# A change to a kernel

A Trainium2 kernel in raw Bass. Each change is traced through the code before it is run; then its result is given, and at the end why.

## The inputs

From the reference program:

~~~python
D_MODEL = 2048
BATCH = 1
SEQ = 256
DEPTH = 1
MEM_LEN = 256
EPS = 1e-6
D_FF = 5504
MLA_HEADS = 8
MLA_NOPE = 128
MLA_ROPE = 64
MLA_QK = MLA_NOPE + MLA_ROPE
MLA_V = 128
MLA_Q_RANK = 512
MLA_KV_RANK = 256
ROPE_BASE = 10000.0
Q_BLOCK = 128
HG_HEADS = 8
HG_DK = 128
HG_DV = 128
HG_CHUNK = 64
MLA_WIDTH = MLA_HEADS * MLA_V
HG_WIDTH = HG_HEADS * HG_DV
MIX_WIDTH = MLA_WIDTH + HG_WIDTH
HG_KW = HG_HEADS * HG_DK
IN_SIZES = (MLA_Q_RANK, MLA_KV_RANK, MLA_ROPE, HG_KW, HG_KW, HG_WIDTH, HG_WIDTH)
IN_COLS = int(sum(IN_SIZES))
IN_SPLITS = [int(v) for v in np.cumsum(IN_SIZES)[:-1]]
MEM_HEADS = 4
MEM_HD = 128
MEM_WIDTH = MEM_HEADS * MEM_HD
kernel_name = "hymba_mla_hgrn2_macaron_layer"
~~~

The reference program's inputs, by name, type and shape:

~~~text
x: float32 [1, 256, 2048]
mem: float32 [1, 256, 2048]
positions: int32 [1, 256]
ffn1_norm: float32 [1, 2048]
ffn1_w_gate: float32 [1, 2048, 5504]
ffn1_w_up: float32 [1, 2048, 5504]
ffn1_w_down: float32 [1, 5504, 2048]
mix_norm: float32 [1, 2048]
w_in: float32 [1, 2048, 4928]
mla_q_a_norm: float32 [1, 512]
mla_w_q_up: float32 [1, 512, 1536]
mla_kv_a_norm: float32 [1, 256]
mla_w_kv_up: float32 [1, 256, 2048]
mla_q_norm: float32 [1, 192]
mla_k_norm: float32 [1, 192]
mla_out_norm: float32 [1, 1024]
hg_lb_logits: float32 [2, 1024]
hg_out_norm: float32 [1, 128]
w_out: float32 [1, 2048, 2048]
xattn_norm: float32 [1, 2048]
mem_norm: float32 [1, 2048]
xattn_w_q: float32 [1, 2048, 512]
xattn_w_kv: float32 [1, 2048, 1024]
xattn_q_norm: float32 [1, 128]
xattn_k_norm: float32 [1, 128]
xattn_w_o: float32 [1, 512, 2048]
ffn2_norm: float32 [1, 2048]
ffn2_w_gate: float32 [1, 2048, 5504]
ffn2_w_up: float32 [1, 2048, 5504]
ffn2_w_down: float32 [1, 5504, 2048]
~~~

## The kernel

This version passes the check below. Parts that the changes do not touch are left out, as marked.

~~~python
# ... lines 1 to 4 stand in the diff
F32 = mybir.dt.float32
F32R = mybir.dt.float32r
I32 = mybir.dt.int32
U8 = mybir.dt.uint8
ALU = mybir.AluOpType
ACT = mybir.ActivationFunctionType
AX = mybir.AxisListType.X
P = 128
NW = 512
RAW = 6
SPLIT = 3
WARM = 14
EPS = 1e-6
RH = 32
HALF = P // 2
LEVELS = 8
# ... lines 21 to 31 left out
    def wait(self):
        if self.n:
            self.eng.wait_ge(self.sem, self.n)
# ... lines 35 to 38 left out
def halves(tiles):
    n = (tiles + 1) // 2
    return (0, n), (n, tiles)
def piece(t, s, k0, k1, width):
# ... lines 43 to 48 stand in the diff
    return ap.unsqueeze(1).broadcast_to([ap.shape[0], n, ap.shape[1]])
def uppers(ap, level):
    return ap.rearrange("p (n u m) -> p n u m", u=2, m=2 ** (level - 1))[:, :, 1, :]
def layer(nc, a, out):
    SEQ, D = a["x"].shape[1:]
    MEM = a["mem"].shape[1]
    FF = a["ffn1_w_gate"].shape[2]
    TT, MT = SEQ // P, MEM // P
    KD, DB = D // P, D // NW
    FT, FA = FF // P, 24
    HALVES = ((0, FA), (FA, FT - FA))
    ROPE = 2 * RH
    QR = a["mla_q_a_norm"].shape[1] // P
    KR = a["mla_kv_a_norm"].shape[1] // P
    QK = a["mla_q_norm"].shape[1]
    AH = a["mla_w_q_up"].shape[2] // QK
    HG = a["hg_lb_logits"].shape[1] // P
    HH = HG // 2
    XH = a["xattn_w_o"].shape[1] // P
    SCALE, X_SCALE = float(QK) ** -0.5, float(P) ** -0.5
    ctx = ExitStack()
    with ctx:
        def sb(name, shape, dt=F32):
            return ctx.enter_context(nc.sbuf_tensor(name, shape, dt))
        def sem(name):
            return ctx.enter_context(nc.semaphore(name))
        x = sb("x_res", [P, TT, D])
        w_hi = sb("w_hi", [P, SPLIT, 4 * NW], F32R)
        stage = sb("stage", [P, 2 * TT, NW])
# ... lines 78 to 85 stand in the diff
        bound = sb("bound", [P, 2, HG])
        sums = sb("sums", [P, 82])
        rsq = sb("rsq", [P, 82])
        half = sb("minus_half", [P, 16])
        smax = sb("score_max", [P, 4, 4])
        ssum = sb("score_sum", [P, 4, 4])
        srec = sb("score_rec", [P, 4, 4])
        KB = 1024
        ring = -(-nc.sbuf_base // 64) * 64
# ... lines 95 to 100 stand in the diff
        def at(name, kb, shape, dt=F32):
            n = 4
            for v in shape[1:]:
                n *= v
            assert kb * KB + n <= slab_bytes, name
            return nc.alloc_sbuf_tensor_at(name, shape, dt, offset=base + int(kb * KB))
        hT_hi = at("hT_hi", 0, [P, KD, SEQ], F32R)
        hT_lo = at("hT_lo", 16, [P, KD, SEQ], F32R)
# ... lines 109 to 112 left out
        A0 = 32
        actT_hi = at("actT_hi", A0, [P, FA, SEQ], F32R)
        actT_lo = at("actT_lo", A0 + 24, [P, FA, SEQ], F32R)
# ... lines 116 to 121 left out
        turns = at("turns", A0 + 66, [P, 2, TT * RH])
# ... lines 123 to 154 left out
        memv = at("memv", A0 + 20, [P, MT, XH * P])
        xqT = at("xqT", A0 + 24, [P, XH, SEQ])
        x_probT = at("x_probT", A0 + 28, [P, 2, TT, 4 * P])
# ... lines 158 to 163 stand in the diff
        tr = ctx.enter_context(nc.psum_tensor("tr", [P, 2, NW], F32))
        small = ctx.enter_context(nc.psum_tensor("small", [P, 2, NW], F32))
        loaded = [sem(f"raw_loaded{s}") for s in range(RAW)]
        hi_done = sem("hi_done")
        lo_done = sem("lo_done")
        slot_used = sem("slot_used")
        acc_taken = [sem("acc_taken0"), sem("acc_taken1")]
        tr_ready = [sem("tr_ready0"), sem("tr_ready1")]
        tr_taken = [sem("tr_taken0"), sem("tr_taken1")]
        t_hi = sem("turned_hi")
        small_ready = [sem("small_ready0"), sem("small_ready1")]
        small_taken = [sem("small_taken0"), sem("small_taken1")]
# ... lines 176 to 183 left out
        out_done = sem("out_done")
        named = {}
        def ev(name):
            if name not in named:
                named[name] = sem(name)
            return named[name]
# ... lines 190 to 192 left out
        col, N_ROWS = {}, 0
# ... lines 194 to 204 left out
        def cols(t, name, i=0, n=None):
            c = at_col[name] + i
            return t[:, c:c + (NORMS[name][0] if n is None else n)]
        slots, blocks, groups, splits, fills = {}, {}, {}, {}, {}
        count = {}
        def number(table, name, n=1):
            table[name] = count.get(id(table), 0)
            count[id(table)] = table[name] + n
        def number_ffn(f):
            for h in range(2):
                pairs = -(-HALVES[h][1] // 4)
                number(slots, (f, "up", h), 8 * pairs)
                number(blocks, (f, "up", h), 2 * pairs)
                number(groups, (f, "up", h), pairs)
                number(splits, (f, "up", h), pairs)
                number(slots, (f, "down", h), len(down_tiles(HALVES[h][1])) * DB)
                number(blocks, (f, "down", h), DB)
                if h == 1 and f == 1:
                    number(groups, (f, "down", h), DB)
                    number(splits, (f, "down", h), DB)
# ... lines 225 to 240 left out
        for n, parts in (("cat_hg", 2), ("qn", 2), ("qp", 1), ("kn", 2), ("kp", 1)):
# ... lines 242 to 263 left out
        number(splits, "xo")
        number(slots, "w_o", DB)
# ... lines 266 to 273 stand in the diff
        ENTRY = {"x2": ((1, "down", 1), "mix_norm"), "x3": ("x_out", "xattn_norm"), "x4": ("x_o", "ffn2_norm")}
        LAST_BLOCK = {"x2": blocks[1, "down", 1] + DB - 1, "x3": blocks["w_out"] + DB - 1, "x4": blocks["w_o"] + DB - 1}
# ... lines 276 to 283 left out
        block = ctx.enter_context(nc.Block())
        @block.sync
        def _(sp):
            def load(c, rep, src, tiles, width):
                c += rep
                if c >= RAW:
                    sp.wait_ge(slot_used, 2 * (c - RAW + 1))
                dst = raw[:, c % RAW, 0:tiles * spacing(width)].rearrange("p (k n) -> p k n", k=tiles)[:, :, 0:width]
# ... lines 292 to 301 stand in the diff
                                load(c + 4 * b + s, rep, rows_of(w, 4 * s, 4, cols), 4, width)
                    if f == 1 and h == 0:
# ... lines 304 to 312 left out
                    cd = slots[f, "down", h]
# ... lines 314 to 373 left out
            for n, w in (("mem_k", a["xattn_w_k"]), ("xq", a["xattn_w_q"][0]), ("mem_v", a["xattn_w_v"])):
                for s in range(4):
                    load(slots[n] + s, 0, rows_of(w, 4 * s, 4, slice(0, NW)), 4, NW)
            for j in range(DB):
# ... lines 378 to 391 stand in the diff
            def norm(name, factor=None):
                n, width = NORMS[name]
# ... lines 394 to 464 left out
            pool.sem_inc(ev("q_turned"), 1)
# ... lines 466 to 471 left out
        def _(act):
            done = Done(act, act_done)
            flat_stage = stage[:].rearrange("p a b -> p (a b)")
            def hi(c, rep, tiles, width):
                c += rep
                for i, (k0, k1) in enumerate(halves(tiles)):
# ... lines 478 to 484 stand in the diff
            def turned_hi(dst, tile0, g, rep, gain=None, tiles=4, same=False):
                for b in range(2):
                    m0, n = b * -(-tiles // 2), (-(-tiles // 2), tiles // 2)[b]
                    act.wait_ge(tr_ready[b], g + rep + 1)
# ... lines 489 to 491 left out
                    else:
                        for m in range(n):
                            k = tile0 + m0 + m
                            ins = nc.scalar.activation(dst[:, k, :], tr[:, b, m * SEQ:(m + 1) * SEQ], ACT.Copy,
                                                       scale=gains[:, gain + k:gain + k + 1])
# ... lines 497 to 512 left out
            def take(B, c_end, dst, func, scale, width=NW):
                act.wait_ge(slot_used, 2 * c_end)
                for t in range(TT):
                    ins = nc.scalar.activation(dst(t), acc[:, B % 2, t, 0:width], func, scale=scale[:, t:t + 1])
                ins.then_inc(acc_taken[B % 2], 1)
            def entry(name, s):
                key, gain = ENTRY[name]
                if s == 2:
                    turned_hi(hT_hi, 4 * (DB - 1), groups[key] + DB - 1, 0, gain=col[gain])
                if s == 3:
# ... lines 523 to 531 stand in the diff
                        first = f == 1 and h == 0 and not prev
                        for s in range(6):
                            if first and s < 4:
# ... lines 535 to 546 left out
                        if prev:
                            act.wait_ge(acc_taken[(b0 + 1) % 2], (b0 + 1) // 2 + k + i)
                        elif h == 0:
                            act.wait_ge(ev("rsq_" + name), 1)
                        act.wait_ge(slot_used, 2 * (c + rep + 4))
                        for t in range(TT):
                            ins = nc.scalar.activation(gate[:, t, 0:width], acc[:, b0 % 2, t, 0:width], ACT.Silu, scale=cols(rsq, name, t, 1))
# ... lines 554 to 561 stand in the diff
                    if tiles % 4:
                        last = full
                        pair(0, full, (tiles % 4) * P)
                    cd = slots[f, "down", h]
                    ns = down_tiles(tiles)
# ... lines 567 to 794 left out
            def x_exps(p):
# ... lines 796 to 804 left out
                for t in range(TT):
                    act.wait_ge(small_taken[t], fills["xattn"] + p + 1)
                act.sem_inc(ev("x_exps"), 1)
            def x_prob_turned(p):
                for t in range(TT):
                    act.wait_ge(tr_ready[t], groups["x_prob"] + p + 1)
                    nc.scalar.activation(x_probT[:, p, t, :], tr[:, t, :], ACT.Copy).then_inc(tr_taken[t], 1)
# ... lines 812 to 815 left out
            act.wait_ge(slot_used, 2 * (slots["mem_v"] + 4))
            nc.scalar.activation(memv[:, 0, :], acc[:, blocks["mem_v"] % 2, 0, :], ACT.Copy, scale=cols(rsq, "mem", 0, 1)).then_inc(ev("memv_taken"), 1)
            x_prob_turned(1)
# ... lines 819 to 824 stand in the diff
            hi(slots[2, "up", 0], 0, 4, NW)
            turned_hi(hT_hi, 8, groups["x_o"] + 2, 0, gain=col["ffn2_norm"])
            ffn(2, "x4")
        @block.vector
        def _(dve):
# ... lines 830 to 832 left out
            def lo(c, rep, tiles, width):
                c += rep
                for i, (k0, k1) in enumerate(halves(tiles)):
                    dve.wait_ge(hi_done, 2 * c + i + 1)
                    v.tensor_tensor(piece(w_lo, c % RAW, k0, k1, width), piece(raw, c % RAW, k0, k1, width),
                                    piece(w_hi, c % SPLIT, k0, k1, width).bitcast(F32), ALU.subtract).then_inc(lo_done, 1)
            def turned_lo(dst_hi, dst, tile0, g, rep, h, hrep, gain=None, tiles=4, same=False):
                for b in range(2):
# ... lines 841 to 853 left out
                    ins.then_inc(tr_taken[b], 1)
            def add_block(B, c_end, j, factor):
                dve.wait_ge(slot_used, 2 * c_end)
# ... lines 857 to 859 left out
                ins.then_inc(acc_taken[B % 2], 1)
            def entry(name, s, c):
                key, gain = ENTRY[name]
                if s == 1:
# ... lines 864 to 872 stand in the diff
                        dve.wait_ge(slot_used, 2 * (c0 + 8 * k + 8 + 8 * i))
                        dve.wait_ge(acc_taken[b0 % 2], b0 // 2 + k + 1 + i)
# ... lines 875 to 877 left out
                        ins.then_inc(acc_taken[B % 2], 1)
                    def pair(i, k, width=NW):
                        c, rep, prev = c0 + 8 * k, 8 * i, k > 0
                        first = f == 1 and h == 0 and not prev
                        for s in range(8):
# ... lines 883 to 888 left out
                            if prev and s == 3:
                                turned_lo(actT_hi, actT_lo, 4 * (i + k - 1), g0 + k - 1, i, h0 + k - 1, i)
                            if not prev and h == 1 and s == 1:
# ... lines 892 to 898 stand in the diff
                    if tiles % 4:
                        width, last = (tiles % 4) * P, full
                        pair(0, full, width)
                    cd, bd = slots[f, "down", h], blocks[f, "down", h]
                    ns = down_tiles(tiles)
# ... lines 904 to 1263 left out
            for p in range(XH // 2):
                for t in range(TT):
                    dve.wait_ge(small_ready[t], fills["xattn"] + XH // 2 + p + 1)
                    v.tensor_tensor(xo[:, t, 2 * p * P:2 * (p + 1) * P].rearrange("p (h c) -> p h c", h=2),
                                    small[:, t, 0:2 * P].rearrange("p (h c) -> p h c", h=2), over(srec[:, p, 2 * t:2 * t + 2], P),
                                    ALU.mult).then_inc(small_taken[t], 1)
# ... lines 1270 to 1273 left out
            for j in range(DB - 1):
                add_block(blocks["w_o"] + j, slots["w_o"] + j + 1, j, 1.0)
                if j > 0:
                    x_o_lo(j - 1)
# ... lines 1278 to 1287 stand in the diff
            mm = nc.tensor.matmul
            def turn(g, rep, srcs):
                for b in range(2):
                    if g:
                        pe.wait_ge(tr_taken[b], g + rep)
                    for n, s in enumerate(srcs[b]):
                        ins = nc.tensor.transpose(tr[:, b, n * P:(n + 1) * P], s, ident[:])
                    ins.then_inc(tr_ready[b], 1)
# ... lines 1296 to 1303 left out
            def slot(c, rep, B, lhs_hi, lhs_lo, k0, tiles, width, first, last, off=0, full=None, signal=True, pieces=None, part=None):
                c += rep
                full = full or spacing(width)
                mid = (tiles + 1) // 2
                for kk in range(*(part or (0, tiles))):
                    if pieces is not first_piece and kk in (0, mid):
                        pe.wait_ge(lo_done, 2 * c + (kk == mid) + 1)
                    if pieces is not None:
                        pieces(kk)
                    w0 = kk * full + off
                    wh, wl = w_hi[:, c % SPLIT, w0:w0 + width], w_lo[:, c % RAW, w0:w0 + width]
                    for t in range(TT):
                        dst = acc[:, B % 2, t, 0:width]
                        xh = lhs_hi[:, k0 + kk, t * P:(t + 1) * P]
                        xl = lhs_lo[:, k0 + kk, t * P:(t + 1) * P]
                        mm(dst, xh, wh, start=first and kk == 0, stop=False)
                        mm(dst, xl, wh, start=False, stop=False)
                        ins = mm(dst, xh, wl, start=False, stop=last and kk == tiles - 1)
# ... lines 1322 to 1337 stand in the diff
            def stands(B):
                pe.wait_ge(acc_taken[B % 2], B // 2 + 1)
            def split_stands(g):
                for b in range(2):
                    pe.wait_ge(tr_taken[b], g + 1)
# ... lines 1343 to 1349 left out
            def fill(f, b):
                if f:
# ... lines 1352 to 1358 stand in the diff
                        for b in range(2):
                            B = b0 + b
                            free(B, k, i)
                            for s in range(4):
# ... lines 1363 to 1367 left out
                                if prev and b == 0 and s == 1:
                                    if f == 1 and h == 0:
                                        pe.wait_ge(ident_in, 16)
                                    pe.wait_ge(acc_taken[(b0 + 1) % 2], (b0 + 1) // 2 + k + i)
                                    turn_features(g0 + k - 1, i, of(nat))
# ... lines 1373 to 1378 stand in the diff
                    if tiles % 4:
                        last = full
                        pair(0, full, (tiles % 4) * P)
                    cd, bd = slots[f, "down", h], blocks[f, "down", h]
                    ns = down_tiles(tiles)
                    for j in range(DB):
                        B = bd + j
                        free(B)
                        k = 0
# ... lines 1388 to 1398 stand in the diff
                                turn_features(g0 + last, 0, of(nat), tiles - 4 * last)
                            if j > 0 and s == 2 and h == 1 and f == 1:
# ... lines 1401 to 1665 left out
    level_mask = np.zeros((P, LEVELS, P), np.int32)
# ... lines 1667 to 1669 left out
    causal = np.zeros((P, 2 * P), np.float32)
# ... lines 1671 to 1703 left out
~~~

## The check

Each version is built for the chip and then run in the instruction-level simulator with its race detector on. The run must end, and the outputs must be finite and agree with the reference within bounds. A version can fail by a data race, a semaphore race, a deadlock, NaN or inf, wrong values, a read of memory that it has not written, or a refusal by the build. The simulator fills memory that was never written with NaN and refuses most reads of bytes that still belong to an earlier tile.

## Change 1, to the kernel above

~~~diff
--- before.py
+++ after.py
@@ -1,4 +1,5 @@
 from contextlib import ExitStack
+from dataclasses import dataclass, field
 import numpy as np
 import concourse.bass as bass
 from concourse import mybir
@@ -43,6 +44,33 @@
     w = spacing(width)
     ap = t[:, s, k0 * w:k1 * w]
     return ap if width == w else ap.rearrange("p (k n) -> p k n", n=w)[:, :, 0:width]
+PLAIN_PARTS = {n: halves(n) for n in range(2, 5)}
+RAW_PARTS = ((0, 1), (2, 4))
+MADE_PARTS = ((0, 2), (2, 4))
+@dataclass
+class Duo:
+    up: bool
+    half: int
+    block: int
+    width: int
+    units: list
+    plains: list
+    raws: list = field(default_factory=list)
+    firsts: list = field(default_factory=list)
+    seconds: list = field(default_factory=list)
+    def place(self, c):
+        for n in range(max(len(self.units), len(self.plains))):
+            if n < len(self.units):
+                self.raws.append(c)
+                c += 2
+            if n < len(self.plains):
+                self.firsts.append(c)
+                c += 1
+        for n in range(len(self.plains)):
+            self.seconds.append(c)
+            c += 1
+        self.end = c
+        return c
 def over(ap, n):
     return ap.unsqueeze(2).broadcast_to([ap.shape[0], ap.shape[1], n])
 def under(ap, n):
@@ -78,8 +106,6 @@
         gate, nat = stage[:, 0:TT, :], stage[:, TT:2 * TT, :]
         ident = sb("ident", [P, P])
         gains = sb("gains", [P, 116])
-        level_mask = sb("level_mask", [P, LEVELS, P], U8)
-        causal = sb("causal", [P, SEQ])
         one = sb("one", [P, 1])
         cs = sb("cos_sin", [P, 2, TT, RH])
         pe_gain = sb("pe_gain", [P, 2, ROPE])
@@ -95,6 +121,11 @@
         sb("ring_fence", [P, (RAW * 8 * KB + ring - nc.sbuf_base) // 4])
         raw = nc.alloc_sbuf_tensor_at("w_raw", [P, RAW, 4 * NW], F32, offset=ring)
         w_lo = nc.alloc_sbuf_tensor_at("w_lo", [P, RAW, 4 * NW], F32R, offset=ring)
+        late = -(-nc.sbuf_base // 64) * 64
+        sb("late_fence", [P, (2 * KB + late - nc.sbuf_base) // 4])
+        level_mask = nc.alloc_sbuf_tensor_at("level_mask", [P, LEVELS, P], U8, offset=late)
+        causal = nc.alloc_sbuf_tensor_at("causal", [P, SEQ], F32, offset=late + KB)
+        flat_1 = nc.alloc_sbuf_tensor_at("flat_1", [P, 2, SEQ], F32, offset=late)
         slab_bytes = 106 * KB + 512
         base = -(-nc.sbuf_base // 64) * 64
         sb("slab_fence", [P, (slab_bytes + base - nc.sbuf_base) // 4])
@@ -158,6 +189,13 @@
         xo = at("xo", A0 + 36, [P, TT, XH * P])
         xoT_hi = at("xoT_hi", A0 + 40, [P, XH, SEQ], F32R)
         xoT_lo = at("xoT_lo", A0 + 44, [P, XH, SEQ], F32R)
+        hS_hi = at("hS_hi", A0 + 48, [P, 2, 4, P], F32R)
+        hS_lo = at("hS_lo", A0 + 52, [P, 2, 4, P], F32R)
+        hS_sum = at("hS_sum", A0 + 52, [P, 2, 4, P])
+        aS_hi = at("aS_hi", A0 + 56, [P, 4, 4, P], F32R)
+        aS_lo = at("aS_lo", A0 + 64, [P, 4, 4, P], F32R)
+        aS_sum = at("aS_sum", A0 + 64, [P, 4, 4, P])
+        flat = [at("flat_0", A0 + 72, [P, 2, SEQ]), flat_1]
         memk_nat = at("memk_nat", A0 + 48, [P, MT, XH * P])
         memk = at("memk", A0 + 52, [P, MT, XH * P])
         acc = ctx.enter_context(nc.psum_tensor("acc", [P, 2, TT, NW], F32))
@@ -266,8 +304,51 @@
         number(blocks, "w_o", DB)
         number(groups, "x_o", DB)
         number(splits, "x_o", DB)
-        number_ffn(2)
+        number(slots, (2, "up", 0), 8)
+        number(blocks, (2, "up", 0), 2)
+        DUOS = []
+        for h, (f0, tiles) in enumerate(HALVES):
+            for b in range(1 - h, -(-tiles // 4)):
+                DUOS.append(Duo(True, h, b, min(4, tiles - 4 * b) * P, [0, 2], [(4, 4), (8, 4), (12, 4)]))
+            for j in range(DB // 2):
+                DUOS.append(Duo(False, h, j, NW, *(([0, 2, 4, 6], [(8, 4), (12, 4), (16, 4), (20, 4)]),
+                                                   ([0, 2, 4], [(6, 4), (10, 3), (13, 3), (16, 3)]))[h]))
+        c = slots[2, "up", 0] + 8
+        fetches = [1] * c
+        fetches[0] = 0
+        for duo in DUOS:
+            fetches += [1] * (duo.place(c) - c)
+            for r in duo.raws:
+                fetches[r], fetches[r + 1] = 2 if duo.up else 1, 0
+            c = duo.end
         M = slots["mix"]
+        def landed(c):
+            return 16 * sum(fetches[c % RAW:c + 1:RAW])
+        GB = blocks[2, "up", 0] % 2
+        PARTS = [small[:, 0, :], small[:, 1, :], tr[:, 1, :]]
+        H_SUMS, A_SUMS = 2, (4, 3)
+        def unit_number(m, n):
+            return sum(len(d.raws) for d in DUOS[:m]) + n
+        def sums_number(m, n):
+            return H_SUMS + sum(A_SUMS[:DUOS[m].half]) + n
+        def turns_of(m):
+            return sum(2 for d in DUOS[:m] if turns_in(d))
+        def turns_in(d):
+            return not (d.up and d.half == 1 and d.block == 0) and (d.up or d.block == 0)
+        def turned_block(m):
+            d = DUOS[m]
+            b = d.block - 1 if d.up else -(-HALVES[d.half][1] // 4) - 1
+            return b, min(4, HALVES[d.half][1] - 4 * b)
+        def up_number(m):
+            return sum(d.up for d in DUOS[:m])
+        def new_sums(m):
+            d = DUOS[m]
+            if not turns_in(d):
+                return []
+            b = turned_block(m)[0]
+            return [2 * b + r for r in flat_rounds(b, d.half)]
+        def flat_rounds(b, half):
+            return [r for r in range(2) if 2 * b + r < A_SUMS[half]]
         FILL_ORDER = ([0, 1, 2, 4], [3, 5, 6, 7])
         LAST_PIECES = [(0, D - NW, D), (1, D - NW, D - NW // 2), (1, D - NW // 2, D)]
         QUERY_HEADS = [(0, 2), (2, 5), (5, AH)]
@@ -292,10 +373,42 @@
                 sp.dma_start(dst, src).then_inc(loaded[c % RAW], 16)
             def rows_of(w, k0, tiles, cols):
                 return w[k0 * P:(k0 + tiles) * P, cols].rearrange("(k p) n -> p k n", p=P)
+            def load_duos(wg, wu, wd):
+                for d in DUOS:
+                    f0 = HALVES[d.half][0]
+                    def load_unit(c, k):
+                        sp.wait_ge(slot_used, 2 * (c - RAW + 1))
+                        if d.up:
+                            cols = slice((f0 + 4 * d.block) * P, (f0 + 4 * d.block) * P + d.width)
+                            tiles = raw[:, c % RAW, :].rearrange("p (k u n) -> p k u n", k=2, u=2)
+                            for u, w in enumerate((wg, wu)):
+                                sp.dma_start(tiles[:, :, u, 0:d.width], rows_of(w, k, 2, cols)).then_inc(loaded[c % RAW], 16)
+                        else:
+                            dst = raw[:, c % RAW, :].rearrange("p (k n) -> p k n", k=2)
+                            sp.dma_start(dst, rows_of(wd, f0 + k, 2, slice(2 * d.block * NW, 2 * (d.block + 1) * NW))).then_inc(loaded[c % RAW], 16)
+                    def load_plain(c, side, k, tiles):
+                        if d.up:
+                            cols = slice((f0 + 4 * d.block) * P, (f0 + 4 * d.block) * P + d.width)
+                            load(c, 0, rows_of((wg, wu)[side], k, tiles, cols), tiles, d.width)
+                        else:
+                            j = 2 * d.block + side
+                            load(c, 0, rows_of(wd, f0 + k, tiles, slice(j * NW, (j + 1) * NW)), tiles, NW)
+                    for n, (k, tiles) in enumerate(d.plains):
+                        if n < len(d.units):
+                            load_unit(d.raws[n], d.units[n])
+                        load_plain(d.firsts[n], 0, k, tiles)
+                    for n, (k, tiles) in enumerate(d.plains):
+                        load_plain(d.seconds[n], 1, k, tiles)
             def load_ffn(f):
                 wg, wu, wd = (a[f"ffn{f}_w_{n}"][0] for n in ("gate", "up", "down"))
                 for h, (f0, tiles) in enumerate(HALVES):
                     c0, full = slots[f, "up", h], tiles // 4
+                    if f == 2:
+                        for b, w in enumerate((wg, wu)):
+                            for s in range(4):
+                                load(c0 + 4 * b + s, 0, rows_of(w, 4 * s, 4, slice(0, NW)), 4, NW)
+                        load_duos(wg, wu, wd)
+                        return
                     def pair(c, rep, cols, width):
                         for b, w in enumerate((wg, wu)):
                             for s in range(4):
@@ -378,14 +491,15 @@
                 load(slots["w_o"] + j, 0, rows_of(a["xattn_w_o"][0], 0, 4, slice(j * NW, (j + 1) * NW)), 4, NW)
             load_ffn(2)
             out_rows = out[0].rearrange("(t p) n -> p t n", p=P)
-            for j in range(DB - 1):
-                B = blocks[2, "down", 1] + j
-                sp.wait_ge(acc_taken[B % 2], B // 2 + 1)
-                sp.dma_start(out_rows[:, :, j * NW:(j + 1) * NW], x[:, :, j * NW:(j + 1) * NW]).then_inc(out_done, 16)
+            last = len(DUOS) - 1
+            sp.wait_ge(ev("second_taken"), TT * last)
+            sp.dma_start(out_rows[:, :, 0:2 * NW], x[:, :, 0:2 * NW]).then_inc(out_done, 16)
+            sp.wait_ge(ev("first_taken"), TT * (last + 1))
+            sp.dma_start(out_rows[:, :, 2 * NW:3 * NW], x[:, :, 2 * NW:3 * NW]).then_inc(out_done, 16)
             for i, (t, c0, c1) in enumerate(LAST_PIECES):
                 sp.wait_ge(ev("last_sum"), i + 1)
                 sp.dma_start(out_rows[:, t, c0:c1], x[:, t, c0:c1]).then_inc(out_done, 16)
-            sp.wait_ge(out_done, 16 * (DB - 1 + len(LAST_PIECES)))
+            sp.wait_ge(out_done, 16 * (2 + len(LAST_PIECES)))
         @block.gpsimd
         def _(pool):
             done = Done(pool, pool_done)
@@ -478,7 +592,7 @@
                     if c == 1 and i == 0:
                         act.wait_ge(first_in[4], 16)
                     else:
-                        act.wait_ge(loaded[c % RAW], 16 * (c // RAW + (c % RAW > 0)))
+                        act.wait_ge(loaded[c % RAW], landed(c))
                     if c >= SPLIT:
                         act.wait_ge(slot_used, 2 * (c - SPLIT) + i + 1)
                     nc.scalar.activation(piece(w_hi, c % SPLIT, k0, k1, width), piece(raw, c % RAW, k0, k1, width), ACT.Copy).then_inc(hi_done, 1)
@@ -523,9 +637,73 @@
                     B = LAST_BLOCK[name]
                     act.wait_ge(acc_taken[B % 2], B // 2 + 1)
                     square_sums(name, x)
+            def sums_hi(dst, src, n):
+                act.wait_ge(ev("sums_made"), n + 1)
+                nc.scalar.activation(dst, src, ACT.Copy).then_inc(ev("sums_hi"), 1)
+            def flat_x():
+                for b in range(2):
+                    act.wait_ge(tr_ready[b], groups["x_o"] + 1)
+                    for m in range(2):
+                        k = 2 * b + m
+                        nc.scalar.activation(flat[b][:, m, :], tr[:, b, m * SEQ:(m + 1) * SEQ], ACT.Copy,
+                                             scale=gains[:, col["ffn2_norm"] + k:col["ffn2_norm"] + k + 1])
+            def hi_raw(c, width):
+                act.wait_ge(loaded[c % RAW], landed(c))
+                for i, (k0, k1) in enumerate(RAW_PARTS):
+                    act.wait_ge(slot_used, 2 * (c - SPLIT) + i + 1)
+                    nc.scalar.activation(piece(w_hi, c % SPLIT, k0, k1, width), piece(raw, c % RAW, k0, k1, width), ACT.Copy).then_inc(hi_done, 1)
+            def hi_made(c, n, width):
+                for i, (k0, k1) in enumerate(MADE_PARTS):
+                    act.wait_ge(ev("combined"), 2 * n + i + 1)
+                    act.wait_ge(slot_used, 2 * (c - SPLIT) + i + 1)
+                    nc.scalar.activation(piece(w_hi, c % SPLIT, k0, k1, width), piece(raw, c % RAW, k0, k1, width), ACT.Copy).then_inc(hi_done, 1)
+            def turn_round_hi(m, r):
+                d, (b, tiles) = DUOS[m], turned_block(m)
+                n = min(2, tiles - 2 * r)
+                act.wait_ge(ev("turn_ready"), turns_of(m) + r + 1)
+                if r in flat_rounds(b, d.half):
+                    act.wait_ge(ev("sums_made"), sums_number(m, 2 * (b - 1) + r) + 1 if b else H_SUMS + d.half * A_SUMS[0])
+                    nc.scalar.activation(flat[r][:].rearrange("p k t -> p (k t)"), tr[:, 0, :], ACT.Copy)
+                nc.scalar.activation(actT_hi[:, 4 * b + 2 * r:4 * b + 2 * r + n, :], tr[:, 0, 0:n * SEQ].rearrange("p (k t) -> p k t", k=n),
+                                     ACT.Copy).then_inc(ev("turn_hi"), 1)
+            def first_part(m, width):
+                act.wait_ge(slot_used, 2 * (DUOS[m].raws[-1] + 2))
+                if DUOS[m].up and turns_in(DUOS[m]):
+                    act.wait_ge(ev("nat_done"), m + 1 - sum(not d.up for d in DUOS[:m]))
+                nc.scalar.activation(gate[:, 0, 0:width], PARTS[0][:, 0:width], ACT.Copy).then_inc(ev("first_part"), 1)
+            def duos():
+                hi_raw(DUOS[0].raws[0], NW)
+                hi_made(DUOS[0].raws[0] + 1, 0, NW)
+                for m, d in enumerate(DUOS):
+                    u0, u1, w = unit_number(m, 0), len(d.raws), d.width
+                    for n, (k, tiles) in enumerate(d.plains):
+                        if 0 < n < u1:
+                            hi_raw(d.raws[n], w)
+                            hi_made(d.raws[n] + 1, u0 + n, w)
+                            if n == 1 and turns_in(d):
+                                turn_round_hi(m, 0)
+                        hi(d.firsts[n], 0, tiles, w)
+                        if n == 1 and turns_in(d):
+                            turn_round_hi(m, 1)
+                        if n == u1:
+                            first_part(m, w)
+                    for n, (k, tiles) in enumerate(d.plains):
+                        if d.up and n == 2:
+                            for t in range(TT):
+                                act.wait_ge(ev("first_taken"), TT * m + t + 1)
+                                nc.scalar.activation(gate[:, t, 0:w], gate[:, t, 0:w], ACT.Silu, scale=cols(rsq, "x4", t, 1)).then_inc(ev("gated"), 1)
+                        hi(d.seconds[n], 0, tiles, w)
+                        if n == 0 and u1 == len(d.plains):
+                            first_part(m, w)
+                    if m + 1 < len(DUOS):
+                        e = DUOS[m + 1]
+                        hi_raw(e.raws[0], e.width)
+                        for v in new_sums(m):
+                            sums_hi(aS_hi[:, v], aS_sum[:, v], sums_number(m, v))
+                        hi_made(e.raws[0] + 1, u0 + u1, e.width)
             def ffn(f, name):
                 for h, (f0, tiles) in enumerate(HALVES):
-                    c0, b0, g0 = slots[f, "up", h], blocks[f, "up", h], groups[f, "up", h]
+                    c0, b0, g0 = slots[f, "up", h], blocks[f, "up", h], groups.get((f, "up", h))
                     full = tiles // 4
                     def pair(i, k, width=NW):
                         c, rep, prev = c0 + 8 * k, 8 * i, k > 0
@@ -554,8 +732,14 @@
                         ins.then_inc(acc_taken[b0 % 2], 1)
                         if not first:
                             hi(c + 6, rep, 4, width)
+                            if f == 2:
+                                for n in range(H_SUMS):
+                                    sums_hi(hS_hi[:, n], hS_sum[:, n], n)
                             hi(c + 7, rep, 4, width)
                     pair(0, 0)
+                    if f == 2:
+                        duos()
+                        return
                     for i in range(full - 1):
                         pair(i, 1)
                     last = full - 1
@@ -819,6 +1003,7 @@
             hi(slots["w_o"] + 1, 0, 4, NW)
             turned_hi(xoT_hi, 0, groups["xo"], 0)
             hi(slots["w_o"] + 2, 0, 4, NW)
+            flat_x()
             turned_hi(hT_hi, 0, groups["x_o"], 0, gain=col["ffn2_norm"])
             hi(slots["w_o"] + 3, 0, 4, NW)
             turned_hi(hT_hi, 4, groups["x_o"] + 1, 0, gain=col["ffn2_norm"])
@@ -864,9 +1049,139 @@
                     add_block(LAST_BLOCK[name], c, DB - 1, FACTOR[name])
                 if s == 2:
                     turned_lo(hT_hi, hT_lo, 4 * (DB - 1), groups[key] + DB - 1, 0, splits[key] + DB - 1, 0, gain=col[gain])
+            def token_sums(dst, src):
+                done(v.tensor_tensor(dst[:, 0, :], src[:, 0, P:SEQ], src[:, 1, P:SEQ], ALU.add))
+                done(v.tensor_tensor(dst[:, 2, :], src[:, 0, 0:P], src[:, 0, P:SEQ], ALU.subtract))
+                done.wait()
+                done(v.tensor_tensor(dst[:, 1, :], dst[:, 0, :], src[:, 0, 0:P], ALU.subtract))
+                done.wait()
+                v.tensor_tensor(dst[:, 3, :], src[:, 1, 0:P], dst[:, 1, :], ALU.subtract).then_inc(ev("sums_made"), 1)
+            def sums_lo(dst, src, part, n):
+                dve.wait_ge(ev("sums_hi"), n + 1)
+                v.tensor_tensor(dst, src, part.bitcast(F32), ALU.subtract).then_inc(ev("sums_split"), 1)
+            def combine(c, n, width):
+                b, made = raw[:, c % RAW, :].rearrange("p (k n) -> p k n", k=4)[:, :, 0:width], raw[:, (c + 1) % RAW, :].rearrange("p (k n) -> p k n", k=4)[:, :, 0:width]
+                dve.wait_ge(loaded[c % RAW], landed(c))
+                dve.wait_ge(slot_used, 2 * (c + 1 - RAW + 1))
+                v.tensor_tensor(made[:, 0:2, :], b[:, 1:4:2, :], b[:, 0:2, :], ALU.subtract).then_inc(ev("combined"), 1)
+                dve.wait_ge(ev("combined"), 2 * n + 1)
+                done(v.tensor_tensor(made[:, 2, :], b[:, 3, :], made[:, 0, :], ALU.subtract))
+                done.wait()
+                v.tensor_tensor(made[:, 3, :], b[:, 2, :], made[:, 2, :], ALU.subtract).then_inc(ev("combined"), 1)
+            def lo_parts(c, parts, width, unit=None):
+                for i, (k0, k1) in enumerate(parts):
+                    if unit is not None and i == 1:
+                        dve.wait_ge(ev("combined"), 2 * unit + 2)
+                    dve.wait_ge(hi_done, 2 * c + i + 1)
+                    v.tensor_tensor(piece(w_lo, c % RAW, k0, k1, width), piece(raw, c % RAW, k0, k1, width),
+                                    piece(w_hi, c % SPLIT, k0, k1, width).bitcast(F32), ALU.subtract).then_inc(lo_done, 1)
+            def turn_round_lo(m, r):
+                b, tiles = turned_block(m)
+                n = min(2, tiles - 2 * r)
+                at_ = slice(4 * b + 2 * r, 4 * b + 2 * r + n)
+                dve.wait_ge(ev("turn_hi"), turns_of(m) + r + 1)
+                v.tensor_tensor(actT_lo[:, at_, :], tr[:, 0, 0:n * SEQ].rearrange("p (k t) -> p k t", k=n), actT_hi[:, at_, :].bitcast(F32),
+                                ALU.subtract).then_inc(ev("turn_taken"), 1)
+            def take_second(m):
+                d = DUOS[m]
+                dve.wait_ge(slot_used, 2 * d.end)
+                for t in range(TT):
+                    if d.up:
+                        w = d.width
+                        dve.wait_ge(ev("parts_taken"), m + 1)
+                        v.tensor_tensor(nat[:, t, 0:w], acc[:, 1 - GB, t, 0:w], nat[:, t, 0:w], ALU.add).then_inc(ev("second_taken"), 1)
+                    else:
+                        at_ = slice((2 * d.block + 1) * NW, (2 * d.block + 2) * NW)
+                        v.scalar_tensor_tensor(x[:, t, at_], acc[:, 1 - GB, t, :], 0.5, x[:, t, at_], ALU.mult, ALU.add).then_inc(ev("second_taken"), 1)
+            def multiply_up(m):
+                w = DUOS[m].width
+                for t in range(TT):
+                    dve.wait_ge(ev("gated"), TT * up_number(m) + t + 1)
+                    dve.wait_ge(ev("second_taken"), TT * m + t + 1)
+                    ins = v.scalar_tensor_tensor(nat[:, t, 0:w], nat[:, t, 0:w], cols(rsq, "x4", t, 1), gate[:, t, 0:w], ALU.mult, ALU.mult)
+                ins.then_inc(ev("nat_done"), 1)
+            def take_first(m):
+                d = DUOS[m]
+                dve.wait_ge(slot_used, 2 * (d.firsts[-1] + 1))
+                for t in range(TT):
+                    if d.up:
+                        w = d.width
+                        dve.wait_ge(ev("parts_taken"), m + 1)
+                        v.tensor_tensor(gate[:, t, 0:w], acc[:, GB, t, 0:w], gate[:, t, 0:w], ALU.add).then_inc(ev("first_taken"), 1)
+                    else:
+                        at_ = slice(2 * d.block * NW, (2 * d.block + 1) * NW)
+                        v.scalar_tensor_tensor(x[:, t, at_], acc[:, GB, t, :], 0.5, x[:, t, at_], ALU.mult, ALU.add).then_inc(ev("first_taken"), 1)
+            def take_parts(m):
+                d, w = DUOS[m], DUOS[m].width
+                p6, p7, p5 = PARTS[1][:, 0:w], PARTS[2][:, 0:w], acc[:, 1 - GB, 1, 0:w]
+                dve.wait_ge(ev("first_part"), m + 1)
+                done(v.tensor_tensor(nat[:, 0, 0:w], p6, gate[:, 0, 0:w], ALU.add))
+                done.wait()
+                done(v.tensor_tensor(gate[:, 1, 0:w], p7, nat[:, 0, 0:w], ALU.add))
+                done(v.tensor_tensor(nat[:, 0, 0:w], p5, nat[:, 0, 0:w], ALU.add))
+                done.wait()
+                v.tensor_tensor(nat[:, 1, 0:w], p5, gate[:, 1, 0:w], ALU.add).then_inc(ev("parts_taken"), 1)
+            def add_parts(m):
+                d = DUOS[m]
+                done.wait()
+                dve.wait_ge(ev("parts_taken"), m + 1)
+                for t, side, part in ((0, 0, gate[:, 0, :]), (1, 0, gate[:, 1, :]), (0, 1, nat[:, 0, :]), (1, 1, nat[:, 1, :])):
+                    at_ = slice((2 * d.block + side) * NW, (2 * d.block + side + 1) * NW)
+                    done(v.scalar_tensor_tensor(x[:, t, at_], part, 0.5, x[:, t, at_], ALU.mult, ALU.add))
+                done.wait()
+            def duos():
+                b0 = blocks[2, "up", 0]
+                combine(DUOS[0].raws[0], 0, NW)
+                lo_parts(DUOS[0].raws[0], RAW_PARTS, NW, 0)
+                lo_parts(DUOS[0].raws[0] + 1, MADE_PARTS, NW)
+                for m, d in enumerate(DUOS):
+                    u0, u1, w = unit_number(m, 0), len(d.raws), d.width
+                    if m == 0:
+                        dve.wait_ge(slot_used, 2 * (slots[2, "up", 0] + 8))
+                        dve.wait_ge(acc_taken[GB], b0 // 2 + 1)
+                        for t in range(TT):
+                            ins = v.scalar_tensor_tensor(nat[:, t, :], acc[:, 1 - GB, t, :], cols(rsq, "x4", t, 1), gate[:, t, :], ALU.mult, ALU.mult)
+                            if t == TT - 1:
+                                done(ins)
+                        done.wait()
+                        dve.sem_inc(acc_taken[1 - GB], 1)
+                        dve.sem_inc(ev("nat_done"), 1)
+                    else:
+                        take_second(m - 1)
+                    for n, (k, tiles) in enumerate(d.plains):
+                        if 0 < n < u1:
+                            combine(d.raws[n], u0 + n, w)
+                            lo_parts(d.raws[n], RAW_PARTS, w, u0 + n)
+                            if n == 1 and turns_in(d):
+                                turn_round_lo(m, 0)
+                            lo_parts(d.raws[n] + 1, MADE_PARTS, w)
+                        lo_parts(d.firsts[n], PLAIN_PARTS[tiles], w)
+                        if n == 0 and m and DUOS[m - 1].up:
+                            multiply_up(m - 1)
+                        if n == 1 and turns_in(d):
+                            turn_round_lo(m, 1)
+                        if n == u1:
+                            take_parts(m)
+                    for n, (k, tiles) in enumerate(d.plains):
+                        if n == 2:
+                            if not d.up:
+                                add_parts(m)
+                            take_first(m)
+                        lo_parts(d.seconds[n], PLAIN_PARTS[tiles], w)
+                        if n == 0 and u1 == len(d.plains):
+                            take_parts(m)
+                    if m + 1 < len(DUOS):
+                        e = DUOS[m + 1]
+                        combine(e.raws[0], u0 + u1, e.width)
+                        for n in new_sums(m):
+                            token_sums(aS_sum[:, n], flat[n % 2])
+                        lo_parts(e.raws[0], RAW_PARTS, e.width, u0 + u1)
+                        for n in new_sums(m):
+                            sums_lo(aS_lo[:, n], aS_sum[:, n], aS_hi[:, n], sums_number(m, n))
+                        lo_parts(e.raws[0] + 1, MADE_PARTS, e.width)
             def ffn(f, name):
                 for h, (f0, tiles) in enumerate(HALVES):
-                    c0, b0, g0, h0 = slots[f, "up", h], blocks[f, "up", h], groups[f, "up", h], splits[f, "up", h]
+                    c0, b0, g0, h0 = slots[f, "up", h], blocks[f, "up", h], groups.get((f, "up", h)), splits.get((f, "up", h))
                     full = tiles // 4
                     def up(i, k, width):
                         B = b0 + 1
@@ -892,7 +1207,16 @@
                                 add_block(b0 - 1, c0, DB - 1, 0.5)
                             if not prev and h == 0 and f == 2:
                                 entry(name, s, c0)
+                            if f == 2 and s == 5:
+                                for n in range(H_SUMS):
+                                    token_sums(hS_sum[:, n], flat[n])
+                            if f == 2 and s == 6:
+                                for n in range(H_SUMS):
+                                    sums_lo(hS_lo[:, n], hS_sum[:, n], hS_hi[:, n], n)
                     pair(0, 0)
+                    if f == 2:
+                        duos()
+                        return
                     for i in range(full - 1):
                         pair(i, 1)
                     width, last = NW, full - 1
@@ -1278,10 +1602,9 @@
                 lo(slots["w_o"] + j + 2 if j + 2 < DB else slots[2, "up", 0], 0, 4, NW)
             x_o_lo(DB - 2)
             ffn(2, "x4")
-            B = blocks[2, "down", 1] + DB - 1
             for t, c0, c1 in LAST_PIECES:
                 dve.wait_ge(ev("last_token"), t + 1)
-                v.scalar_tensor_tensor(x[:, t, c0:c1], acc[:, B % 2, t, c0 - D + NW:c1 - D + NW], 0.5, x[:, t, c0:c1],
+                v.scalar_tensor_tensor(x[:, t, c0:c1], acc[:, 1 - GB, t, c0 - D + NW:c1 - D + NW], 0.5, x[:, t, c0:c1],
                                        ALU.mult, ALU.add).then_inc(ev("last_sum"), 1)
         @block.tensor
         def _(pe):
@@ -1322,16 +1645,109 @@
                     if signal and kk in (mid - 1, tiles - 1):
                         ins.then_inc(slot_used, 1)
                 return ins
-            def last_slot(c, B, k0, tiles):
+            def product(dst, lhs_hi, lhs_lo, c, k, width, first, last):
+                wh = w_hi[:, c % SPLIT, k * NW:k * NW + width]
+                wl = w_lo[:, c % RAW, k * NW:k * NW + width]
+                mm(dst, lhs_hi, wh, start=first, stop=False)
+                mm(dst, lhs_lo, wh, start=False, stop=False)
+                return mm(dst, lhs_hi, wl, start=False, stop=last)
+            def turn_round(m, r):
+                b, tiles = turned_block(m)
+                n = turns_of(m) + r
+                if n:
+                    pe.wait_ge(ev("turn_taken"), n)
+                else:
+                    pe.wait_ge(tr_taken[0], groups["x_o"] + DB)
+                pe.wait_ge(ev("nat_done"), 1 + sum(turns_in(d) for d in DUOS[:m]))
+                for i, k in enumerate(range(2 * r, min(2 * r + 2, tiles))):
+                    for t in range(TT):
+                        ins = nc.tensor.transpose(tr[:, 0, (2 * i + t) * P:(2 * i + t + 1) * P], nat[:, t, k * P:(k + 1) * P], ident[:])
+                ins.then_inc(ev("turn_ready"), 1)
+            def by_token(part, k):
+                return part[:, k, 0:P], part[:, k, P:SEQ]
+            def unit(m, n, middle=None):
+                d = DUOS[m]
+                c, k, w = d.raws[n], d.units[n], d.width
+                hi_, lo_ = (hT_hi, hT_lo) if d.up else (actT_hi, actT_lo)
+                s_hi, s_lo = (hS_hi, hS_lo) if d.up else (aS_hi, aS_lo)
+                A11, A12, A22 = ([p[:, k + i, t * P:(t + 1) * P] for p in (hi_, lo_)] for i, t in ((0, 0), (1, 0), (1, 1)))
+                S1, S2, S3, S4 = ([p[:, n, i, :] for p in (s_hi, s_lo)] for i in range(4))
+                P1, P6, P7 = (p[:, 0:w] for p in PARTS)
+                first, last = n == 0, n == len(d.raws) - 1
+                b0 = blocks[2, "up", 0]
+                if first:
+                    pe.wait_ge(ev("sums_split"), H_SUMS if d.up else sums_number(m, 0) + A_SUMS[d.half])
+                    if m:
+                        pe.wait_ge(ev("parts_taken"), m)
+                    else:
+                        for t in range(TT):
+                            pe.wait_ge(small_taken[t], fills["xattn"] + XH)
+                        pe.wait_ge(tr_taken[1], groups["x_o"] + DB)
+                pe.wait_ge(lo_done, 2 * c + 1)
+                product(P1, *A11, c, 0, w, first, last).then_inc(slot_used, 1)
+                if first:
+                    if m:
+                        pe.wait_ge(ev("first_taken"), TT * m)
+                    else:
+                        pe.wait_ge(acc_taken[GB], b0 // 2 + 1)
+                pe.wait_ge(lo_done, 2 * c + 2)
+                product(acc[:, GB, 0, 0:w], *A12, c, 2, w, first, False)
+                if first:
+                    if m:
+                        pe.wait_ge(ev("second_taken"), TT * (m - 1) + 1)
+                    else:
+                        pe.wait_ge(acc_taken[1 - GB], (b0 + 1) // 2 + 1)
+                product(acc[:, 1 - GB, 0, 0:w], *S4, c, 3, w, first, False).then_inc(slot_used, 1)
+                if middle is not None:
+                    middle()
+                c += 1
+                pe.wait_ge(lo_done, 2 * c + 1)
+                product(P7, *S3, c, 1, w, first, last)
+                if first and m:
+                    pe.wait_ge(ev("second_taken"), TT * m)
+                product(acc[:, 1 - GB, 1, 0:w], *S1, c, 0, w, first, last).then_inc(slot_used, 1)
+                pe.wait_ge(lo_done, 2 * c + 2)
+                product(P6, *S2, c, 2, w, first, last)
+                product(acc[:, GB, 1, 0:w], *A22, c, 3, w, first, False).then_inc(slot_used, 1)
+            def plain(m, side, n, middle=None):
+                d = DUOS[m]
+                c, (k0, tiles), w = (d.firsts, d.seconds)[side][n], d.plains[n], d.width
+                hi_, lo_ = (hT_hi, hT_lo) if d.up else (actT_hi, actT_lo)
+                last, mid = n == len(d.plains) - 1, (tiles + 1) // 2
+                for kk in range(tiles):
+                    if kk in (0, mid):
+                        pe.wait_ge(lo_done, 2 * c + (kk == mid) + 1)
+                    if kk == mid and middle is not None:
+                        middle()
+                    for t in range(TT):
+                        if side == 1 and n == 0 and kk == 0 and t == 1:
+                            pe.wait_ge(ev("parts_taken"), m + 1)
+                        at_ = slice(t * P, (t + 1) * P)
+                        ins = product(acc[:, GB if side == 0 else 1 - GB, t, 0:w], hi_[:, k0 + kk, at_], lo_[:, k0 + kk, at_], c, kk, w,
+                                      side == 1 and t == 1 and n == 0 and kk == 0, last and kk == tiles - 1)
+                    if kk in (mid - 1, tiles - 1):
+                        ins.then_inc(slot_used, 1)
+            def last_plain(m):
+                d = DUOS[m]
+                c, (k0, tiles) = d.seconds[-1], d.plains[-1]
                 pe.wait_ge(lo_done, 2 * c + 2)
                 for t in range(TT):
                     for kk in range(tiles):
-                        dst, n = acc[:, B % 2, t, :], slice(kk * NW, (kk + 1) * NW)
-                        xh, xl = (part[:, k0 + kk, t * P:(t + 1) * P] for part in (actT_hi, actT_lo))
-                        mm(dst, xh, w_hi[:, c % SPLIT, n], start=False, stop=False)
-                        mm(dst, xl, w_hi[:, c % SPLIT, n], start=False, stop=False)
-                        ins = mm(dst, xh, w_lo[:, c % RAW, n], start=False, stop=kk == tiles - 1)
+                        at_ = slice(t * P, (t + 1) * P)
+                        ins = product(acc[:, 1 - GB, t, :], actT_hi[:, k0 + kk, at_], actT_lo[:, k0 + kk, at_], c, kk, NW, False, kk == tiles - 1)
                     ins.then_inc(ev("last_token"), 1)
+            def duos():
+                for m, d in enumerate(DUOS):
+                    turns = turns_in(d)
+                    for n in range(len(d.plains)):
+                        if n < len(d.raws):
+                            unit(m, n, (lambda: turn_round(m, 1)) if n == 1 and turns else None)
+                        plain(m, 0, n, (lambda: turn_round(m, 0)) if n == 0 and turns else None)
+                    for n in range(len(d.plains)):
+                        if m == len(DUOS) - 1 and n == len(d.plains) - 1:
+                            last_plain(m)
+                        else:
+                            plain(m, 1, n)
             def free(B, k=0, i=0):
                 if B + 2 * k >= 2:
                     pe.wait_ge(acc_taken[B % 2], B // 2 + k + i)
@@ -1352,7 +1768,7 @@
                     pe.wait_ge(small_taken[b], f)
             def ffn(f, name):
                 for h, (f0, tiles) in enumerate(HALVES):
-                    c0, b0, g0 = slots[f, "up", h], blocks[f, "up", h], groups[f, "up", h]
+                    c0, b0, g0 = slots[f, "up", h], blocks[f, "up", h], groups.get((f, "up", h))
                     full = tiles // 4
                     def pair(i, k, width=NW):
                         c, rep, prev = c0 + 8 * k, 8 * i, k > 0
@@ -1373,6 +1789,9 @@
                                 if not prev and b == 0 and h == 0 and f == 2:
                                     entry(name, s)
                     pair(0, 0)
+                    if f == 2:
+                        duos()
+                        return
                     for i in range(full - 1):
                         pair(i, 1)
                     last = full - 1
@@ -1388,11 +1807,7 @@
                         for s in range(len(ns)):
                             if j == 0 and s == last:
                                 split_stands(g0 + last)
-                            c = cd + len(ns) * j + s
-                            if f == 2 and h == 1 and j == DB - 1 and s == len(ns) - 1:
-                                last_slot(c, B, k, ns[s])
-                                continue
-                            slot(c, 0, B, actT_hi, actT_lo, k, ns[s], NW, s == 0, s == len(ns) - 1)
+                            slot(cd + len(ns) * j + s, 0, B, actT_hi, actT_lo, k, ns[s], NW, s == 0, s == len(ns) - 1)
                             k += ns[s]
                             if j == 0 and s == 1:
                                 pe.wait_ge(acc_taken[(b0 + 1) % 2], (b0 + 1) // 2 + last + 1)
~~~

### Trace

1. Hunks in order.
- Top: `dataclass`, `Duo`, part tables.
- SBUF: `level_mask` and `causal` move under `late_fence`, sharing bytes with new `flat_1`.
- Slab: `hS_*`, `aS_*`, `flat_0` above `actT`.
- Numbering: `number_ffn(2)` replaced by 8 slots, 2 blocks and `DUOS`; `fetches`, `landed`, counting helpers.
- sync: `load_duos`, new output waits.
- ACT: `landed`, `flat_x`, `hi_raw`, `hi_made`, turn rounds, `first_part`, `duos`.
- DVE: `token_sums`, `combine`, takes, `duos`.
- PE: `product`, `unit`, `plain`, `last_plain`, `turn_round`, `duos`; banks of `acc`, both `small`, both `tr`.

2. Space. `FA = 24`, so `actT_hi` is A0..A0+24 KiB and `actT_lo` A0+24..A0+48. hS_hi 48..52, hS_lo 52..56, aS_hi 56..64, aS_lo 64..72, flat_0 72..74. A0+74 = 106 KiB, under the 106.5 KiB slab. Fixed bytes: x 16384, w_hi 24576, stage 8192, small tensors about 2980, ring 49152, late 2048, slab 109056; about 212388. The limit is about 208 KiB. The late fence starts where the 64-aligned ring ends, so it adds no padding; the 2 KiB it holds are the two removed tensors. The total stays where it was, apart from a few alignment bytes.

3. Algebra. With token halves as rows: `dst[0]` = A21+A22, `dst[2]` = A11-A21, `dst[1]` = S1-A11, `dst[3]` = A12-S2. In `combine`, `b[:, 1:4:2]` is tiles 1, 3, minus tiles 0, 1: made0 = B12-B11, made1 = B22-B12; made2 = B22-made0; made3 = B21-made2. This is Winograd's form with the sign of T4 turned. `unit` sums A12·B21 and A22·made3 into the GB pair, S4·B22 into [1-GB,0], P5 into [1-GB,1]. `take_parts` gives gate0 = P1, gate1 = P1+P6+P7, nat0 = P1+P6+P5, nat1 = gate1+P5. These are the four quadrants' missing terms. Values agree.

4. PSUM start flags. `acc[GB,0]`, `acc[GB,1]` and `acc[1-GB,0]` start in unit 0 and continue through `plain`. `acc[1-GB,1]` holds P5 until `parts_taken >= m+1`; then side 1, t=1, kk=0 starts it afresh. Each is its own 2 KiB bank, so the bank-wide bit clearing that the Trainium skill's PSUM page describes touches no other sum.

5. Do banks collide? P1 waits `parts_taken >= m`, which follows ACT's `first_part` copy. `acc[GB,0]` waits `first_taken >= TT*m`; `acc[1-GB,0]` waits `TT*(m-1)+1`, `acc[1-GB,1]` waits `TT*m` of `second_taken`. After take_second(m-1) the count is 2m. The numbers match. `tr[:,0]` goes PE, `turn_ready`, ACT, `turn_hi`, DVE, `turn_taken`, PE. At m=0, `small_taken` at `fills["xattn"] + XH` and `tr_taken` at `groups["x_o"] + DB` hold the new tenants back. VectorE operands in each new instruction include one PSUM tensor at most.

6. Ring and loads. An up duo takes 10 slots: raw 0,1; first 2; raw 3,4; firsts 5,6; seconds 7..9. Down takes 16, or 14 for half 1. A unit's raw slot has 2 fetches for up, 1 for down, and its made slot 0; `landed` sums `fetches` over the same ring slot, waiting for both DMAs in full. For old slots it equals `c // RAW + (c % RAW > 0)`, since `fetches[0] = 0`. `load_unit` and `combine` wait `slot_used` 2*(c-5) for their own slots, hence the previous tenant is finished. Each unit slot yields two `slot_used` increments, each plain slot two.

7. `w_lo` shares bytes with `raw`: can it destroy an input of `combine`? Tile 0 is replaced after made0 and made1 have been waited for (`combined >= 2n+1`). Tiles 2 and 3 wait `combined >= 2n+2` and ACT's `hi_done`. Made tiles wait `hi_done`. That closes it. Tile 1 of a raw slot is never split and never multiplied.

8. Width 384 (m=11, block 4 of half 1). `product` and `combine` step 512, `piece` steps `spacing(width)`. That function is left out; `piece`'s branch on `width == w` allows padding, but its value for 384 is not shown. This stays open.

9. Counts for `nat`. `DUOS` is 5 up, 2 down, 5 up, 2 down. `turn_round` waits 1 + earlier turning duos: m=0:1, m=5:6, m=8:7, m=12:11. `nat_done` after the pair and n up duos is 1+n: 1, 6, 7, 11. ACT's `first_part` at m=8 waits 9-2 = 7. At m=7 it has no such wait, but its `slot_used` wait follows `lo_done` work that DVE issues after add_parts(6) and its `done.wait()`. `gated` uses TT*up_number on both sides in effect.

10. Sums. `sums_made` order is 2 for hS, 4, then 3. Flat reuse at b=1 waits the sum of b=0; half 1 waits 2+4 = 6. PE waits 2, 6, 9. `flat_x` precedes `turned_hi` on ACT, and DVE's `turned_lo` is behind that, so group 0 of x_o is not overwritten; it covers tiles 0..3, the two hS units. `flat_1` lies on masks whose uses come in the earlier mixing part, largely left out.

11. Deadlock, middle trip m=1. PE stops in slot 2 for `nat_done`; DVE gives it after lo of slot 2, with `gated` already made in m=0. ACT has done hi of slots 3 and 4 (needing slots 0 and 1) before `turn_round_hi(0)`. DVE combines slot 3, splits it, then takes round 0. PE's round 1 sits after slot 3's second product, whose lo was already issued. ACT's slot 5 needs only slot 2. At the duo boundary, DVE splits the next raw and made slots before `take_second`, whose wait needs only slots of m; PE then proceeds. At the start, `sums_hi` follows hi(c+6), and DVE's s=5 sums need no later ACT step. No cycle found.

12. Same-engine hazards. `take_parts` waits after nat0 and again before nat1; `combine` and `token_sums` wait between dependent writes; `add_parts` waits before `take_first` adds to the same columns of x. The read of nat0 for gate1 is followed by an in-place write of nat0, issued later on VectorE with no wait between the two.

13. Output. `second_taken >= 2*13` covers columns 0:1024; `first_taken >= 2*14` covers 1024:1536; the last block goes through `last_token` and three pieces. The count is 2+3 = 5 DMAs. `last_plain` finishes token half 0 in one bank and half 1 in another, so the early read is apart from the writes. Old names such as `blocks[2, "down", 1]` are replaced in the printed hunks; `groups.get` avoids missing keys.

14. Weighing: no printed line gives a fault. The riskiest access is `combine` writing an unloaded ring slot and reading one that `w_lo` overwrites; `dve.wait_ge(slot_used, 2 * (c + 1 - RAW + 1))` and the `combined` waits close it. Spacing at 384 and left-out slab lifetimes carry the remaining risk. The forecast is a pass.

Verdict before the run: it passes the check (chance of passing: 77 in 100).

### Result

The version passed the check. It also gave the right result on a Trainium2 chip.

## Why change 1 passed

A near version failed with a data race:

~~~text
RaceCondition: Single-core race (core 0)
WRITE(w_hi) without proper synchronization with prior op READ(w_hi) which is PE instruction #8446, but this WRITE is only synchronized with PE instructions through #8441.
Prior Instruction I-16575 :  PE Matmult out=[dt.float32@acc_set+512:[[2048, 128], [1, 512]]] in=[dt.float32r@w_hi_set+2560:[[6144, 128], [1, 512]], dt.float32r@actT_lo_61_set+4736:[[6144, 128], [1, 128]]] start_tensor_calc=False stop_tensor_calc=False tile_size=(128, 128) tile_position=(0, 0) 
[cut]
~~~

From that version to this one:

~~~diff
--- before.py
+++ after.py
@@ -313,5 +313,5 @@
             for j in range(DB // 2):
                 DUOS.append(Duo(False, h, j, NW, *(([0, 2, 4, 6], [(8, 4), (12, 4), (16, 4), (20, 4)]),
-                                                   ([0, 2, 4], [(6, 4), (10, 4), (14, 3), (17, 2)]))[h]))
+                                                   ([0, 2, 4], [(6, 4), (10, 3), (13, 3), (16, 3)]))[h]))
         c = slots[2, "up", 0] + 8
         fetches = [1] * c
@@ -1671,6 +1671,6 @@
                 hi_, lo_ = (hT_hi, hT_lo) if d.up else (actT_hi, actT_lo)
                 s_hi, s_lo = (hS_hi, hS_lo) if d.up else (aS_hi, aS_lo)
-                A11, A12, A22 = ((p[:, k + i, t * P:(t + 1) * P] for p in (hi_, lo_)) for i, t in ((0, 0), (1, 0), (1, 1)))
-                S1, S2, S3, S4 = ((p[:, n, i, :] for p in (s_hi, s_lo)) for i in range(4))
+                A11, A12, A22 = ([p[:, k + i, t * P:(t + 1) * P] for p in (hi_, lo_)] for i, t in ((0, 0), (1, 0), (1, 1)))
+                S1, S2, S3, S4 = ([p[:, n, i, :] for p in (s_hi, s_lo)] for i in range(4))
                 P1, P6, P7 = (p[:, 0:w] for p in PARTS)
                 first, last = n == 0, n == len(d.raws) - 1
~~~

`w_hi` has three slots, and `hi(c)` refills one half by half: piece i waits `act.wait_ge(slot_used, 2 * (c - SPLIT) + i + 1)`, the old tenant's (i+1)-th increment. A piece may therefore cover only tiles the old tenant has read by then or never reads.

The near version's `(17, 2)` broke that. `plain` has `mid = 1` for two tiles and increments after tile 0, while a refill of three or four tiles writes tiles 0 and 1 in its first piece.

The message fits exactly. `w_hi_set+2560` is slot 1, tile 1. `actT_lo_61_set+4736` is 18*256+128: tile 18, second token half, so `(17, 2)` at kk = 1. With consecutive ids, kk = 0 ends at #8441, the count the write waited for; #8446 is the second of three matmuls for kk = 1, t = 1. The refilling slot is not named; it is likely three slots later.

Here `(10, 3), (13, 3), (16, 3)` gives `mid = 2`, so the first increment follows tiles 0 and 1. Unit slots hold too: a raw slot's tile 1 is never multiplied, and a made slot reads tiles 1 and 0 before its first increment.

The bracketed lists also matter. Nested generators would read `i` and `t` late, giving every operand the last values: likely wrong results, not run alone. The rule comes from the code's counts and the message.

The trace in hindsight. Steps 5 to 7 and 9 to 11 carried the forecast, with counts that recount correctly except as follows. Step 11 is false in "after slot 3's second product": `middle()` follows three products (A11, A12 and S4); no deadlock follows either way. Step 6's "each plain slot two" leaves out the very last slot: `last_plain` increments `last_token` and never `slot_used`, and nothing waits for that slot's count.

The reasons were incomplete. Step 6 closed reuse of the six-slot ring, but no step compared the pieces written to three-slot `w_hi` with the tiles read before each `slot_used` increment, where the near version raced. Step 3 took the operands A and S as written without testing when they are evaluated.

Step 8 rested on the left-out `spacing`; the pass supports a step of 512 at width 384. Step 10's mask lifetimes rested on left-out lines; the race-checked run found no conflict there.

To carry over. When tile counts per slot change in a buffer refilled half by half, check for each old and new tenant pair that the tiles the first piece writes were all read before the old tenant's first increment, or are never read by it.
